# Sharing the low-part split of the normalised activations between GpSimd and VectorE in every half and stage, with a per-engine readiness semaphore

A Trainium2 kernel in raw Bass, reviewed for correctness before it was run.

## The reference

~~~python
import jax
import jax.numpy as jnp
from jax import lax
import numpy as np
D_MODEL = 1024
BATCH = 1
SEQ = 2048
DEPTH = 1
N_MIXERS = 4
N_HEADS = 16
HEAD_DIM = D_MODEL // N_HEADS
D_FF = ((8 * D_MODEL // 3 + 127) // 128) * 128
SHORT_CONV_K = 3
CONFORMER_K = 31
FFN_CONV_K = 3
FOX_Q_BLOCK = 128
MOBA_BLOCK = 256
MOBA_TOPK = 3
MOBA_Q_CHUNK = 64
ALIBI_MAX_EXP = 8.0
RMS_EPS = 1e-6
LN_EPS = 1e-5
NEG_INF = -1e30
kernel_name = 'hybrid_interleaved_conv_fox_moba_block'
def rmsnorm(x, g):
    xf = x.astype(jnp.float32)
    y = xf * lax.rsqrt(jnp.mean(xf * xf, axis=-1, keepdims=True) + RMS_EPS)
    return (y * g.astype(jnp.float32)).astype(x.dtype)
def layernorm(x, g, b):
    xf = x.astype(jnp.float32)
    xc = xf - jnp.mean(xf, axis=-1, keepdims=True)
    y = xc * lax.rsqrt(jnp.mean(xc * xc, axis=-1, keepdims=True) + LN_EPS)
    return (y * g.astype(jnp.float32) + b.astype(jnp.float32)).astype(x.dtype)
def causal_dwconv(x, w):
    k = w.shape[0]
    return lax.conv_general_dilated(
        x, w[:, None, :].astype(x.dtype), window_strides=(1,), padding=[(k - 1, 0)],
        dimension_numbers=('NWC', 'WIO', 'NWC'), feature_group_count=x.shape[-1])
def to_heads(t):
    b, s, _ = t.shape
    return t.reshape(b, s, N_HEADS, HEAD_DIM).transpose(0, 2, 1, 3)
def from_head_blocks(o):
    n, b, h, blk, dh = o.shape
    return o.transpose(1, 0, 3, 2, 4).reshape(b, n * blk, h * dh)
def alibi_slopes():
    return jnp.exp2(-ALIBI_MAX_EXP * jnp.arange(1, N_HEADS + 1, dtype=jnp.float32) / N_HEADS)
def short_conv_mixer(h, w_in, w_conv, w_out):
    b_gate, c_gate, xh = jnp.split(h @ w_in, 3, axis=-1)
    return (b_gate * causal_dwconv(c_gate * xh, w_conv)) @ w_out
def conformer_conv_mixer(h, w_in, w_dw, b_dw, ln_g, ln_b, w_out):
    a, g = jnp.split(h @ w_in, 2, axis=-1)
    u = causal_dwconv(a * jax.nn.sigmoid(g), w_dw) + b_dw
    return jax.nn.silu(layernorm(u, ln_g, ln_b)) @ w_out
def fox_attention(h, w_in, b_f, g_q, g_k, w_out):
    b, s, d = h.shape
    q, k, v, f_logit = jnp.split(h @ w_in, [d, 2 * d, 3 * d], axis=-1)
    q = rmsnorm(to_heads(q), g_q)
    k = rmsnorm(to_heads(k), g_k)
    v = to_heads(v)
    log_f = jax.nn.log_sigmoid((f_logit + b_f).astype(jnp.float32))
    cum_f = jnp.cumsum(log_f, axis=1).transpose(0, 2, 1)
    n_blk = s // FOX_Q_BLOCK
    q_blk = q.reshape(b, N_HEADS, n_blk, FOX_Q_BLOCK, HEAD_DIM).transpose(2, 0, 1, 3, 4)
    f_blk = cum_f.reshape(b, N_HEADS, n_blk, FOX_Q_BLOCK).transpose(2, 0, 1, 3)
    k_pos = jnp.arange(s)
    scale = HEAD_DIM ** -0.5
    def block(args):
        q_i, f_i, i = args
        q_pos = i * FOX_Q_BLOCK + jnp.arange(FOX_Q_BLOCK)
        logits = jnp.einsum('bhqd,bhkd->bhqk', q_i, k, preferred_element_type=jnp.float32) * scale
        logits = jnp.where(k_pos[None, :] <= q_pos[:, None],
                           logits + (f_i[..., :, None] - cum_f[:, :, None, :]), NEG_INF)
        p = jax.nn.softmax(logits, axis=-1)
        return jnp.einsum('bhqk,bhkd->bhqd', p.astype(v.dtype), v)
    o = lax.map(block, (q_blk, f_blk, jnp.arange(n_blk)))
    return from_head_blocks(o) @ w_out
def moba_attention(h, w_in, g_q, g_k, w_out):
    b, s, d = h.shape
    q, k, v = jnp.split(h @ w_in, 3, axis=-1)
    q = rmsnorm(to_heads(q), g_q)
    k = rmsnorm(to_heads(k), g_k)
    v = to_heads(v)
    n_kb = -(-s // MOBA_BLOCK)
    pad = ((0, 0), (0, 0), (0, n_kb * MOBA_BLOCK - s), (0, 0))
    kp = jnp.pad(k, pad)
    vp = jnp.pad(v, pad)
    k_blocks = kp.reshape(b, N_HEADS, n_kb, MOBA_BLOCK, HEAD_DIM)
    k_mean = jnp.mean(k_blocks.astype(jnp.float32), axis=3)
    kb_flat = k_blocks.reshape(b * N_HEADS, n_kb, MOBA_BLOCK, HEAD_DIM)
    vb_flat = vp.reshape(b * N_HEADS, n_kb, MOBA_BLOCK, HEAD_DIM)
    top_k = min(MOBA_TOPK, n_kb)
    slopes = alibi_slopes()[None, :, None, None]
    blk_ids = jnp.arange(n_kb)
    offs = jnp.arange(MOBA_BLOCK)
    scale = HEAD_DIM ** -0.5
    gather = jax.vmap(lambda blocks, ids: blocks[ids])
    def chunk(ci):
        q0 = ci * MOBA_Q_CHUNK
        own = q0 // MOBA_BLOCK
        q_pos = q0 + jnp.arange(MOBA_Q_CHUNK)
        qc = lax.dynamic_slice_in_dim(q, q0, MOBA_Q_CHUNK, axis=2)
        gate = jnp.einsum('bhqd,bhnd->bhqn', qc.astype(jnp.float32), k_mean)
        gate = jnp.where(blk_ids < own, gate, NEG_INF)
        _, sel = lax.top_k(gate, top_k)
        valid = sel < own
        ids = sel.reshape(b * N_HEADS, MOBA_Q_CHUNK * top_k)
        k_sel = gather(kb_flat, ids).reshape(b, N_HEADS, MOBA_Q_CHUNK, top_k, MOBA_BLOCK, HEAD_DIM)
        v_sel = gather(vb_flat, ids).reshape(b, N_HEADS, MOBA_Q_CHUNK, top_k, MOBA_BLOCK, HEAD_DIM)
        pos_sel = sel[..., None] * MOBA_BLOCK + offs
        s_sel = jnp.einsum('bhqd,bhqjkd->bhqjk', qc, k_sel, preferred_element_type=jnp.float32) * scale
        s_sel = s_sel - slopes[..., None] * (q_pos[:, None, None] - pos_sel).astype(jnp.float32)
        s_sel = jnp.where(valid[..., None], s_sel, NEG_INF).reshape(b, N_HEADS, MOBA_Q_CHUNK, top_k * MOBA_BLOCK)
        k_own = lax.dynamic_slice_in_dim(kp, own * MOBA_BLOCK, MOBA_BLOCK, axis=2)
        v_own = lax.dynamic_slice_in_dim(vp, own * MOBA_BLOCK, MOBA_BLOCK, axis=2)
        own_pos = own * MOBA_BLOCK + offs
        s_own = jnp.einsum('bhqd,bhkd->bhqk', qc, k_own, preferred_element_type=jnp.float32) * scale
        s_own = jnp.where(own_pos[None, :] <= q_pos[:, None],
                          s_own - slopes * (q_pos[:, None] - own_pos[None, :]).astype(jnp.float32), NEG_INF)
        p = jax.nn.softmax(jnp.concatenate([s_sel, s_own], axis=-1), axis=-1).astype(v.dtype)
        p_sel = p[..., :top_k * MOBA_BLOCK].reshape(b, N_HEADS, MOBA_Q_CHUNK, top_k, MOBA_BLOCK)
        p_own = p[..., top_k * MOBA_BLOCK:]
        return (jnp.einsum('bhqjk,bhqjkd->bhqd', p_sel, v_sel)
                + jnp.einsum('bhqk,bhkd->bhqd', p_own, v_own))
    o = lax.map(chunk, jnp.arange(s // MOBA_Q_CHUNK))
    return from_head_blocks(o) @ w_out
def conv_ffn(h, w_up, w_conv, w_down):
    u, g = jnp.split(h @ w_up, 2, axis=-1)
    return (jax.nn.silu(causal_dwconv(u, w_conv)) * g) @ w_down
def setup_inputs(seed: int = 0) -> dict:
    key = jax.random.key(seed)
    ks = iter(jax.random.split(key, 40))
    f32 = jnp.float32
    D = D_MODEL
    def w(shape, fan_in, mult=1.0):
        return jax.random.normal(next(ks), shape, f32) * (mult * fan_in ** -0.5)
    def gain(shape):
        return 1.0 + 0.02 * jax.random.normal(next(ks), shape, f32)
    def bias(shape):
        return 0.02 * jax.random.normal(next(ks), shape, f32)
    n_a, n_b, n_c, n_d = [len(range(m, DEPTH, N_MIXERS)) for m in range(N_MIXERS)]
    return {
        'x': jax.random.normal(next(ks), (BATCH, SEQ, D), f32),
        'c': jax.random.normal(next(ks), (BATCH, D), f32),
        'ln_mix_g': gain((DEPTH, D)),
        'ln_ffn_g': gain((DEPTH, D)),
        'ada_w': w((DEPTH, D, 6 * D), D, 0.5),
        'ada_b': bias((DEPTH, 6 * D)),
        'ffn_up': w((DEPTH, D, 2 * D_FF), D),
        'ffn_conv': w((DEPTH, FFN_CONV_K, D_FF), FFN_CONV_K),
        'ffn_down': w((DEPTH, D_FF, D), D_FF),
        'sc_in': w((n_a, D, 3 * D), D),
        'sc_conv': w((n_a, SHORT_CONV_K, D), SHORT_CONV_K),
        'sc_out': w((n_a, D, D), D),
        'cf_in': w((n_b, D, 2 * D), D),
        'cf_dw': w((n_b, CONFORMER_K, D), CONFORMER_K),
        'cf_dw_b': bias((n_b, D)),
        'cf_ln_g': gain((n_b, D)),
        'cf_ln_b': bias((n_b, D)),
        'cf_out': w((n_b, D, D), D),
        'fox_in': w((n_c, D, 3 * D + N_HEADS), D),
        'fox_bf': jax.random.uniform(next(ks), (n_c, N_HEADS), f32, 1.0, 4.0),
        'fox_qn': gain((n_c, HEAD_DIM)),
        'fox_kn': gain((n_c, HEAD_DIM)),
        'fox_out': w((n_c, D, D), D),
        'moba_in': w((n_d, D, 3 * D), D),
        'moba_qn': gain((n_d, HEAD_DIM)),
        'moba_kn': gain((n_d, HEAD_DIM)),
        'moba_out': w((n_d, D, D), D),
    }
def reference(x, c, ln_mix_g, ln_ffn_g, ada_w, ada_b, ffn_up, ffn_conv, ffn_down,
              sc_in, sc_conv, sc_out, cf_in, cf_dw, cf_dw_b, cf_ln_g, cf_ln_b, cf_out,
              fox_in, fox_bf, fox_qn, fox_kn, fox_out, moba_in, moba_qn, moba_kn, moba_out):
    cond = jax.nn.silu(c)
    for i in range(DEPTH):
        kind = i % N_MIXERS
        j = i // N_MIXERS
        mod = cond @ ada_w[i] + ada_b[i]
        sh1, sc1, gt1, sh2, sc2, gt2 = [m[:, None, :] for m in jnp.split(mod, 6, axis=-1)]
        h = rmsnorm(x, ln_mix_g[i]) * (1.0 + sc1) + sh1
        if kind == 0:
            y = short_conv_mixer(h, sc_in[j], sc_conv[j], sc_out[j])
        elif kind == 1:
            y = conformer_conv_mixer(h, cf_in[j], cf_dw[j], cf_dw_b[j], cf_ln_g[j], cf_ln_b[j], cf_out[j])
        elif kind == 2:
            y = fox_attention(h, fox_in[j], fox_bf[j], fox_qn[j], fox_kn[j], fox_out[j])
        else:
            y = moba_attention(h, moba_in[j], moba_qn[j], moba_kn[j], moba_out[j])
        x = x + gt1 * y
        h = rmsnorm(x, ln_ffn_g[i]) * (1.0 + sc2) + sh2
        x = x + gt2 * conv_ffn(h, ffn_up[i], ffn_conv[i], ffn_down[i])
    return x
_drawn_inputs = setup_inputs
def setup_inputs(seed=0):
    import zlib
    import numpy as np
    out = dict(_drawn_inputs(seed))
    spreads = {}
    factors = {'ln_mix_g': 4.511, 'ln_ffn_g': 39.138}
    for name, (base, spread) in spreads.items():
        noise = np.random.default_rng([zlib.crc32(name.encode()), seed]).standard_normal(out[name].shape)
        drawn = base * np.exp(spread * noise) if base else spread * noise
        out[name] = jnp.asarray(drawn.astype(out[name].dtype))
    for name, factor in factors.items():
        out[name] = (out[name] * factor).astype(out[name].dtype)
    return out
~~~

## The kernel before

This version passed the check below.

Parts that the change does not touch are left out, as marked.

~~~python
from contextlib import ExitStack
import concourse.bass as bass
from concourse import mybir
F32 = mybir.dt.float32
F32R = mybir.dt.float32r
BF16 = mybir.dt.bfloat16
ALU = mybir.AluOpType
ACT = mybir.ActivationFunctionType
P = 128
RMS_EPS = 1e-6
HALVES = 2
BLOCK = 512
KIB = 1024
def decoder_layer(nc, x, c, ln_mix_g, ln_ffn_g, ada_w, ada_b, ffn_up, ffn_conv, ffn_down,
                  sc_in, sc_conv, sc_out, out):
    _, SEQ, D = x.shape
    F = ffn_down.shape[1]
    SPAN = SEQ // HALVES
    NK = D // P
    NF = F // P
    NB = SPAN // BLOCK
    NT = SPAN // P
    TB = BLOCK // P
    GROUPS = NF // 2
    TAPS = 3
    assert NB == 2 and NK == 8 and D == 2 * BLOCK and NF % 2 == 0 and GROUPS % 2 == 1
    UB = 3 * NK
    UC = 2 * (NK // 2)
    UP = 4
    UE = 6 * (GROUPS - 1)
    UNITS = UB + UC + UP + UE + 2
    C0, P0, E0, L0 = UB, UB + UC, UB + UC + UP, UB + UC + UP + UE
    assert UNITS % 2 == 0 and UB % 6 == 0
    def slot_of(i):
        if i < C0:
            return i % 3
        return (3, 0, 1, 2)[i % 4] if i < P0 else (3, 2, 0, 1)[(i - P0) % 4]
    def occupant_of(i):
        j = i - 1
        while slot_of(j % UNITS) != slot_of(i):
            j -= 1
        return j
    x_t = x[0].rearrange("(t p) d -> t p d", p=P)
    out_t = out[0].rearrange("(t p) d -> t p d", p=P)
# ... lines 45 to 49 left out
    with ExitStack() as ctx:
        arena_base = (nc.sbuf_base + 63) // 64 * 64
        arena_bytes = 204 * KIB
        ctx.enter_context(nc.sbuf_tensor("arena", [P, (arena_bytes + 64) // 4], F32))
        at = [arena_base]
        def region(size):
            start = at[0]
            at[0] += (size + 31) // 32 * 32
            assert at[0] <= arena_base + arena_bytes, "arena"
            return start
        def place(name, shape, dt, offset):
            return nc.alloc_sbuf_tensor_at(name, shape, dt, offset=offset)
        h_hi = place("h_hi", [P, NB, NK, BLOCK], F32R, region(32 * KIB))
        h_lo_at = region(32 * KIB)
        h_lo = place("h_lo", [P, NB, NK, BLOCK], F32R, h_lo_at)
# ... lines 65 to 67 left out
        x1_at = region(32 * KIB)
        x1 = place("x1", [P, NT, D], F32, x1_at)
        Y_at = region(32 * KIB)
        y = place("y", [P, NK, SPAN], F32, Y_at)
# ... lines 72 to 94 left out
        V_ADA, V_C = 0, 6 * NK
        V_GM, V_GF = V_C + NK, V_C + 2 * NK
        V_SC = V_GF + NK
# ... lines 98 to 103 left out
        mod_tmp = place("mod_tmp", [P, NK], F32, region(32))
        sumsq = place("sumsq", [P, 4 * NT], F32, region(128))
        mean_sq = place("mean_sq", [P, 4 * NT], F32, region(128))
        rstd = place("rstd", [P, 4 * NT], F32, region(128))
        minus_half = place("minus_half", [P, 1], F32, region(32))
        m_halo = place("m_halo", [P, NK, 2], F32, region(NK * 8))
        u_halo = place("u_halo", [P, NF, 2], F32, region(NF * 8))
        ps = ctx.enter_context(nc.psum_tensor("ps", [P, 8, BLOCK], F32))
        def sem(name):
            return ctx.enter_context(nc.semaphore(name))
        vec_loaded, gate_bias_loaded = sem("vec_loaded"), sem("gate_bias_loaded")
        const_made, ident_zeroed = sem("const_made"), sem("ident_zeroed")
        vec_transposed, cols_made, cond_made = sem("vec_transposed"), sem("cols_made"), sem("cond_made")
        early_ada_loaded = [sem(f"early_ada_loaded{i}") for i in range(8)]
        ada_loaded = [sem(f"ada_loaded{i}") for i in range(8)]
        ada_used, mod_reduced, mod_made = sem("ada_used"), sem("mod_reduced"), sem("mod_made")
        mod_step = sem("mod_step")
        raw_loaded = [sem(f"raw_loaded{i}") for i in range(2)]
        w_hi_made, w_ready, w_used, gate_folded = sem("w_hi_made"), sem("w_ready"), sem("w_used"), sem("gate_folded")
        load_turns, split_turns = sem("load_turns"), sem("split_turns")
        x_staged = [sem(f"x_staged{i}") for i in range(NT)]
        squared, rstd_made, rstd_step = sem("squared"), sem("rstd_made"), sem("rstd_step")
        normed, transposed = sem("normed"), sem("transposed")
        modulated, modulated_act = sem("modulated"), sem("modulated_act")
        h_hi_made, h_ready = sem("h_hi_made"), sem("h_ready")
        early_transposed, early_hi_made, early_ready = sem("early_transposed"), sem("early_hi_made"), sem("early_ready")
        first_modulated = {"DVE": sem("first_modulated"), "ACT": sem("first_modulated_act")}
        first_lo_made = sem("first_lo_made")
        proj_done, c_copied, m_made = sem("proj_done"), sem("c_copied"), sem("m_made")
        m_tapped, conv_step, y_made = sem("m_tapped"), sem("conv_step"), sem("y_made")
        y_hi_made, y_split, y_used = sem("y_hi_made"), sem("y_split"), sem("y_used")
        mixer_done, mixer_scaled, x1_made = sem("mixer_done"), sem("mixer_scaled"), sem("x1_made")
        x1_loaded = [sem(f"x1_loaded{i}") for i in range(NB)]
        up_done, u_tapped, ffn_conv_step = sem("up_done"), sem("u_tapped"), sem("ffn_conv_step")
        convolved, silu_made, gated_made = sem("convolved"), sem("silu_made"), sem("gated_made")
        mid_hi_made, mid_ready = sem("mid_hi_made"), sem("mid_ready")
        down_done, down_added, out_stored = sem("down_done"), sem("down_added"), sem("out_stored")
        VECTORS = [("shift", 0), ("scale", 0), ("gate", 0), ("shift", 1), ("scale", 1), ("gate", 1)]
        def ada_place(p, k):
            return (k, 1) if p == 0 else (k % 4, 2 * p + k // 4)
        def ada_count(p, k):
            return 2 * NK + NK * (p - 1) + k
        def half_of_pair(t, f):
            return t[:, f * D:(f + 1) * D].rearrange("p (v n) -> p v n", v=2)
        def tile_index(h, stage, t):
            return 2 * NT * h + NT * stage + t
        def stage_of(stage, t):
            return (stage_h if t < TB else stage_y)[:, t % TB, :]
        def by_halves(h, stage, t):
            return h == 0 and stage == 0 and t < TB
        def mod_count(h, stage, t):
            return tile_index(h, stage, t) + 1 - TB
        def first_mod_owner(t, f):
            return "DVE" if (t, f) == (0, 1) else "ACT"
        def first_mod_count(t, f):
            return sum(first_mod_owner(u % TB, u // TB) == first_mod_owner(t, f) for u in range(TB * f + t + 1))
        def lo_shares(h, stage, t, early=False):
            if by_halves(h, stage, t):
                return (slice(0, 4), None) if early else (slice(4, 6), slice(6, 8))
            return (slice(0, 4), slice(4, 8)) if h == 0 and stage == 0 else (slice(0, NK), None)
        def bank_of(h, stage, t, k):
            if by_halves(h, stage, t):
                return (t if k < 4 else (1, 2, 3, 5)[t])
            if h == 0 and stage == 0:
                return ((2, 3), (1, 5))[t % 2][k // 4]
            return (4 if stage == 1 and t >= TB else 0) + 2 * (t % 2) + k // 4
        def proj_count(h, chunk, j, b, first=False):
            return 2 * 3 * NK * h + 2 * 3 * chunk + (3 * b + j if first else 2 * j + b) + 1
        def sum_bank(v):
            return 7 if v < 2 else 2
        ITEMS = NF * NB
        DOWNS = 2 * NT
        NEXT_A = (0, 1, 2, 3, 5, 6, 7)
        block = ctx.enter_context(nc.Block())
        @block.sync
        def _(sp):
# ... lines 180 to 192 left out
            def load_raw(r, src, n):
                if not (isinstance(n, int) and n < 2):
                    sp.wait_ge(w_ready, n - 1)
                    sp.sem_inc(load_turns, 1)
# ... lines 197 to 199 left out
            def sc_in_stripe(chunk, j):
                return sc_in_v[:, :, bass.ds(((j + 1) % 3) * D + chunk * P, P)]
            def up_stripe(chunk, j):
                return up_v[:, :, bass.ds(j * F + chunk * P, P)]
            def load_x(h, t):
                if h > 0 and t == 0:
                    sp.wait_ge(up_done, 2 * ITEMS * h)
                if h > 0 and t == TB:
                    sp.wait_ge(down_done, DOWNS * (GROUPS * h - 1))
                sp.dma_start(stage_of(0, t), x_t[NT * h + t]).then_inc(x_staged[t], 16)
            def load_b(U, pair):
                for j in range(6):
                    load_raw(j % 2, sc_in_stripe(2 * pair + j // 3, j % 3), U + 6 * pair + j)
            def load_residual(h, b):
                sp.dma_start(x1[:, TB * b:TB * b + TB, :],
                             x_t[NT * h + TB * b:NT * h + TB * b + TB].rearrange("t p d -> p t d")
                             ).then_inc(x1_loaded[b], 16)
            for h in range(HALVES):
                U = UNITS * h
                if h == 0:
# ... lines 220 to 234 left out
                    load_first_ada(1, range(6, NK))
                    for t in range(TB, NT):
                        load_x(h, t)
                    for i, v in enumerate((2, 5)):
# ... lines 239 to 257 left out
                else:
                    sp.wait_ge(out_stored, 16 * NT * h)
                load_residual(h, 0)
                for i in range(UC):
# ... lines 262 to 278 left out
                if h + 1 < HALVES:
# ... lines 280 to 282 left out
                    load_raw(1, sc_in_stripe(0, 1), U + UNITS + 1)
                    for t in range(TB, NT):
                        load_x(h + 1, t)
                for t in range(NT):
                    sp.wait_ge(down_added, DOWNS * (GROUPS * (h + 1) - 1) + 2 * t + 2 + 4)
                    sp.dma_start(out_t[NT * h + t], x1[:, t, :]).then_inc(out_stored, 16)
            sp.wait_ge(out_stored, 16 * NT * HALVES)
        @block.gpsimd
        def _(pool):
            pool.memset(ident[:], 0.0).then_inc(ident_zeroed, 1)
            pool.memset(ones[:], 1.0)
            pool.memset(minus_half[:], -0.5)
            pool.memset(m_halo[:], 0.0)
            pool.memset(u_halo[:], 0.0)
            pool.wait_ge(ident_zeroed, 1)
            pool.affine_select(out=ident[:], in_=ident[:], compare_op=ALU.not_equal, fill=1.0,
                               base=0, pattern=[[-1, P]], channel_multiplier=1).then_inc(const_made, 1)
            def split(n, n2, slot, used, gate=None):
                r, m = n2
                pool.wait_ge(raw_loaded[r], 16 * (m + 1))
                if used is not None:
                    pool.wait_ge(w_used, used)
                if gate is not None:
                    pool.tensor_tensor(raw[:, r, :], raw[:, r, :], gate_row[:, 1, :], ALU.mult).then_inc(gate_folded, 1)
                    pool.wait_ge(gate_folded, gate)
                pool.sem_inc(split_turns, 1)
                pool.tensor_scalar(w_hi[:, slot, :], raw[:, r, :], 1.0, 1.0, ALU.mult, ALU.mult).then_inc(w_hi_made, 1)
                pool.wait_ge(w_hi_made, n + 1)
                pool.tensor_tensor(w_lo[:, slot, :], raw[:, r, :], w_hi[:, slot, :].bitcast(F32),
                                   ALU.subtract).then_inc(w_ready, 1)
            def take_rstd(h, stage, t):
                i = tile_index(h, stage, t)
                pool.wait_ge(squared, i + 1)
                pool.tensor_scalar(mean_sq[:, i:i + 1], sumsq[:, i:i + 1], 1.0 / D, RMS_EPS,
                                   ALU.mult, ALU.add).then_inc(rstd_step, 1)
                pool.wait_ge(rstd_step, i + 1)
                pool.tensor_tensor(rstd[:, i:i + 1], mean_sq[:, i:i + 1], minus_half[:], ALU.pow).then_inc(rstd_made, 1)
            def norm(t):
                pool.wait_ge(rstd_made, t + 1)
                pool.tensor_scalar(stage_of(0, t), stage_of(0, t), rstd[:, t:t + 1], 1.0, ALU.mult, ALU.mult
                                   ).then_inc(normed, 1)
            def make_h_lo(h, stage, t, early=False):
                i = tile_index(h, stage, t)
                b, tt = divmod(t, TB)
                cut = slice(tt * P, tt * P + P)
                ks = lo_shares(h, stage, t, early)[0]
                pool.wait_ge(early_hi_made if early else h_hi_made, i + 1)
                if t >= TB:
                    pool.wait_ge(h_ready, i)
                    if h == 0 and stage == 0:
                        pool.wait_ge(first_lo_made, TB)
                pool.tensor_tensor(h_lo[:, b, ks, cut], stage_of(stage, t).rearrange("p (k n) -> p k n", k=NK)[:, ks],
                                   h_hi[:, b, ks, cut].bitcast(F32), ALU.subtract
                                   ).then_inc(early_ready if early else h_ready, 1)
            def split_at(U, i, extra=0, extra_raw=0, gate=None):
                o = occupant_of(i)
                used = None if U + o < 0 else U + o + 1 + extra
                split(U + i + extra, (i % 2, (U + i) // 2 + extra_raw), slot_of(i), used, gate)
            for h in range(HALVES):
                U = UNITS * h
                for t in range(TB):
                    take_rstd(h, 0, t)
                split_at(U, 0)
                split_at(U, 1)
                if h == 0:
                    for t in range(TB):
# ... lines 349 to 353 left out
                    for t in range(TB):
                        make_h_lo(h, 0, t)
                    for t in range(TB + 2, NT):
                        take_rstd(h, 0, t)
                        norm(t)
                else:
                    for t in range(TB):
                        make_h_lo(h, 0, t)
                        take_rstd(h, 0, TB + t)
                for t in range(TB, NT):
                    make_h_lo(h, 0, t)
                for i in range(3 if h == 0 else 2, 6):
                    split_at(U, i)
                with pool.Fori(0, NK // 2 - 1) as pair:
                    for i in range(6, 12):
                        split_at(U, i, 6 * pair, 3 * pair)
# ... lines 370 to 385 left out
                split_at(U, P0 + 3)
                for t in range(TB + 1, NT):
                    make_h_lo(h, 1, t)
                if h == 0:
                    pool.wait_ge(mod_made, len(VECTORS))
                folded = 2 * GROUPS * h
                with pool.Fori(0, (GROUPS - 1) // 2) as g2:
                    for j in range(12):
                        e, i = divmod(j, 6)
                        split_at(U, E0 + j, 12 * g2, 6 * g2,
                                 gate=folded + 4 * g2 + 2 * e + i - 4 + 1 if i >= 4 else None)
                for i in range(2):
                    split_at(U, L0 + i, gate=folded + 2 * (GROUPS - 1) + i + 1)
        @block.scalar
        def _(act):
            def square(h, stage, t):
                i = tile_index(h, stage, t)
                if stage == 0:
                    act.wait_ge(x_staged[t], 16 * (h + 1))
                    src = stage_of(stage, t)
                else:
                    act.wait_ge(x1_made, 2 * NT * h + NT + t + 1)
                    src = x1[:, t, :]
                if i > 0:
                    act.wait_ge(squared, i)
                act.activation(square_out[:], src, ACT.Square, accum_out=sumsq[:, i:i + 1]).then_inc(squared, 1)
            def norm(h, stage, t):
                i = tile_index(h, stage, t)
                act.wait_ge(rstd_made, i + 1)
                src = stage_of(stage, t) if stage == 0 else x1[:, t, :]
                act.activation(stage_of(stage, t), src, ACT.Copy, scale=rstd[:, i:i + 1]).then_inc(normed, 1)
            def modulate(h, stage, t, early=False):
                i = tile_index(h, stage, t)
                ks = range(NK // 2, NK)
                done = modulated_act
# ... lines 421 to 429 left out
            def stage_b(h, chunk, first=False):
                N = NB * NK * h
# ... lines 432 to 451 left out
            def ffn_item(h, q, qe, chunk, chunk_e, b, par, j):
                Q = ITEMS * h + q + qe
# ... lines 454 to 489 left out
            for h in range(HALVES):
# ... lines 491 to 521 left out
                if h + 1 < HALVES:
# ... lines 523 to 525 left out
                    for t in range(1, TB):
                        modulate(h + 1, 0, t)
                        norm(h + 1, 0, TB + t - 1)
                        square(h + 1, 0, TB + t)
                    norm(h + 1, 0, NT - 1)
                    for t in range(TB, NT):
                        modulate(h + 1, 0, t)
        @block.vector
        def _(dve):
            def add_product(ada_sum, tile, k, n):
                if k == 0:
                    dve.tensor_scalar(ada_sum, tile, cond[:, k:k + 1], None, ALU.mult).then_inc(ada_used, 1)
                else:
                    dve.wait_ge(ada_used, n)
# ... lines 540 to 552 left out
            def first_mod_vectors(f):
                ks = slice(f * NK // 2, (f + 1) * NK // 2)
                shift, scale = (ps[:, sum_bank(0), (2 * f + v) * 4:(2 * f + v + 1) * 4] for v in range(2))
                dve.wait_ge(mod_reduced, f + 1)
# ... lines 557 to 577 left out
            def modulate(h, stage, t, early=False):
                i = tile_index(h, stage, t)
                ks, made = range(NK // 2), range(NK)
                halves = by_halves(h, stage, t)
# ... lines 582 to 591 left out
                if len(ks):
                    op.then_inc(first_modulated["DVE"] if halves else modulated, 1)
                b, tt = divmod(t, TB)
                if halves:
                    f = 0 if early else 1
                    dve.wait_ge(first_modulated[first_mod_owner(t, f)], first_mod_count(t, f))
                else:
                    dve.wait_ge(modulated, mod_count(h, stage, t))
                    dve.wait_ge(modulated_act, mod_count(h, stage, t))
                made = slice(made[0], made[-1] + 1)
                dve.tensor_copy(h_hi[:, b, made, tt * P:tt * P + P],
                                dst.rearrange("p (k n) -> p k n", k=NK)[:, made]
                                ).then_inc(early_hi_made if early else h_hi_made, 1)
                lo = lo_shares(h, stage, t, early)[1]
                if lo is not None:
                    dve.wait_ge(h_hi_made, i + 1)
                    if t == TB:
                        dve.wait_ge(h_ready, TB)
                        dve.wait_ge(first_lo_made, TB)
                    dve.tensor_tensor(h_lo[:, b, lo, tt * P:tt * P + P], dst.rearrange("p (k n) -> p k n", k=NK)[:, lo],
                                      h_hi[:, b, lo, tt * P:tt * P + P].bitcast(F32), ALU.subtract).then_inc(first_lo_made, 1)
            def stage_b(h, chunk, first=False, last=False):
                N = NB * NK * h
                def tap(w):
                    return cols[:, bass.ds(V_SC + w * NK + chunk, 1)]
                def yb(b):
                    return y[:, bass.ds(chunk, 1), b * BLOCK:(b + 1) * BLOCK].rearrange("p a n -> p (a n)")
                halo = m_halo[:, bass.ds(chunk, 1), :].rearrange("p a n -> p (a n)")
                dve.tensor_copy(m[:, 0:2], halo)
                for b in range(NB):
                    dve.wait_ge(c_copied, N + NB * chunk + b + 1)
                    dve.wait_ge(proj_done, proj_count(h, chunk, 1, b, first))
                    dve.tensor_tensor(m[:, 2 + b * BLOCK:2 + (b + 1) * BLOCK], ps[:, 6 + b, :], c_copy[:, b, :],
                                      ALU.mult).then_inc(m_made, 1)
                for b in range(NB):
                    dve.wait_ge(m_tapped, N + NB * chunk + b + 1)
# ... lines 628 to 642 left out
            def make_y_lo(h, n):
                grp, s = n // 4 % 2, n % 4
                dve.wait_ge(y_hi_made, 16 * h + n + 1)
                dve.tensor_tensor(y_lo[:, n % 2], y[:, 2 * s:2 * s + 2, grp * BLOCK:(grp + 1) * BLOCK],
                                  y_hi[:, n % 2].bitcast(F32), ALU.subtract).then_inc(y_split, 1)
            def residual(h, group):
                dh, grp = divmod(group, 2)
                cut = slice(dh * BLOCK, (dh + 1) * BLOCK)
                if h == 0 and group == 0:
                    dve.wait_ge(mod_made, len(VECTORS))
                if dh == 0:
# ... lines 654 to 663 left out
            def ffn_item(h, q, qe, chunk, chunk_e, b, par, j):
                Q = ITEMS * h + q + qe
# ... lines 666 to 668 left out
                def tap(w):
                    return cols[:, bass.ds(V_FC + w * NF + ce, 1)]
                dve.wait_ge(u_tapped, Q + 1)
                dve.scalar_tensor_tensor(out=g, in0=us[:, j, 1 + b * BLOCK:1 + (b + 1) * BLOCK], scalar=tap(1),
# ... lines 673 to 679 left out
                dve.wait_ge(mid_hi_made, Q + 1)
                cut = slice(b * BLOCK, (b + 1) * BLOCK)
                dve.tensor_tensor(mid_lo[par][:, j, cut], g, mid_hi[par][:, j, cut].bitcast(F32),
                                  ALU.subtract).then_inc(mid_ready, 1)
            def add_down(h, g, ge, next_a=False):
                N = DOWNS * (GROUPS * h + g + ge)
                for r in range(DOWNS):
                    t, dh = divmod(r, 2)
                    cut = slice(dh * BLOCK, (dh + 1) * BLOCK)
                    dve.wait_ge(down_done, N + r + 1)
                    dve.tensor_tensor(x1[:, t, cut], ps[:, 4 + r % 4, :], x1[:, t, cut], ALU.add).then_inc(down_added, 1)
                    if next_a and dh == 1 and t in NEXT_A:
                        modulate(h + 1, 0, NEXT_A.index(t))
            dve.sem_inc(down_added, 4)
# ... lines 694 to 706 left out
            dve.wait_ge(mod_made, 2)
            for t in range(NT):
                modulate(0, 0, t)
            for h in range(HALVES):
# ... lines 711 to 720 left out
                else:
                    dve.wait_ge(out_stored, 16 * NT * h)
                    with dve.Fori(0, NK - 1) as chunk:
                        stage_b(h, chunk)
                stage_b(h, NK - 1, last=True)
                for n in range(2, 16):
                    make_y_lo(h, n)
                    if n % 4 == 0 and n > 0:
                        residual(h, n // 4 - 1)
                for t in range(TB):
# ... lines 731 to 746 left out
                if h + 1 < HALVES:
                    for t in range(len(NEXT_A), NT):
                        modulate(h + 1, 0, t)
        @block.tensor
        def _(pe):
            def products(bank, pairs, start=True, stop=True, gone=(), first_done=None):
                last = len(pairs) - 1
                gone = list(gone)
                for i, ((s_hi, s_lo), (v_hi, v_lo)) in enumerate(pairs):
                    a = pe.matmul(ps[:, bank, :], s_hi, v_hi, start=start and i == 0, stop=False)
                    b = pe.matmul(ps[:, bank, :], s_hi, v_lo, start=False, stop=False)
                    op = pe.matmul(ps[:, bank, :], s_lo, v_hi, start=False, stop=stop and i == last)
                    if i == 0:
                        for done, signal in zip((a, b), gone):
                            done.then_inc(signal, 1)
                        if first_done is not None:
                            op.then_inc(first_done, 1)
                return op
            def project(slot, b, bank, gone=(), ks=range(NK)):
                return products(bank, [((w_hi[:, slot, k * P:(k + 1) * P], w_lo[:, slot, k * P:(k + 1) * P]),
                                        (h_hi[:, b, k, :], h_lo[:, b, k, :])) for k in ks],
                                ks[0] == 0, ks[-1] == NK - 1, gone=gone)
            def transpose_tile(h, stage, t, early=False):
                i = tile_index(h, stage, t)
                src = stage_of(stage, t)
                pe.wait_ge(normed, i + 1)
                ks = range(NK)
                if by_halves(h, stage, t):
                    ks = range(NK // 2) if early else range(NK // 2, NK)
                    if not early:
                        pe.wait_ge(first_modulated["ACT"], first_mod_count(min(t + 1, TB - 1), 0))
                if stage == 1 and t == TB:
                    pe.wait_ge(x1_made, 16 * h + 16)
                before = [u for u in range(t) if bank_of(h, stage, u, NK - 1) == bank_of(h, stage, t, NK - 1)]
                if h == 0 and stage == 0 and t == TB:
                    pe.wait_ge(first_modulated["ACT"], first_mod_count(2, 1))
                elif h == 0 and stage == 0 and t == TB + 1:
                    pe.wait_ge(first_modulated["DVE"], first_mod_count(0, 1))
                    pe.wait_ge(first_modulated["ACT"], first_mod_count(TB - 1, 1))
                elif before:
                    pe.wait_ge(modulated, mod_count(h, stage, before[-1]))
                    pe.wait_ge(modulated_act, mod_count(h, stage, before[-1]))
                for k in ks:
                    op = pe.transpose(ps[:, bank_of(h, stage, t, k), (k % 4) * P:(k % 4 + 1) * P],
                                      src[:, k * P:(k + 1) * P], ident[:])
                op.then_inc(early_transposed if early else transposed, 1)
            def first_reduce_mod(f):
                pe.wait_ge(ada_used, NK * (f + 1))
                for v in range(2):
                    for k in range(NK // 2):
                        at = (2 * f + v) * 4 + k
                        op = pe.matmul(ps[:, sum_bank(0), at:at + 1], ada_sum[:, f * D:(f + 1) * D][:, v * BLOCK + k * P:v * BLOCK + (k + 1) * P],
                                       ones[:, 0:1], start=True, stop=True)
                op.then_inc(mod_reduced, 1)
            def reduce_mod(v):
                part = ada_sum[:, v % 2 * D:(v % 2 + 1) * D]
                pe.wait_ge(ada_used, ada_count(v // 2, NK))
                if v > 2:
                    pe.wait_ge(mod_made, v)
                if VECTORS[v][0] == "gate":
                    for i in range(2):
                        op = pe.matmul(ps[:, sum_bank(v) + i, :], ones[:], part[:, i * BLOCK:(i + 1) * BLOCK],
# ... lines 809 to 813 left out
                op.then_inc(mod_reduced, 1)
            def first_chunk():
                early, late = range(NK // 2), range(NK // 2, NK)
                banks = (4, 6, 0)
                for t in range(TB):
                    transpose_tile(0, 0, t)
                pe.wait_ge(early_ready, TB)
                pe.wait_ge(w_ready, 1)
                project(0, 0, banks[0], ks=early)
                first_reduce_mod(1)
                pe.wait_ge(w_ready, 2)
                project(1, 0, banks[1], ks=early)
                pe.wait_ge(w_ready, 3)
                project(2, 0, banks[2], ks=early)
                transpose_tile(0, 0, TB)
                pe.wait_ge(first_lo_made, TB)
                pe.wait_ge(h_ready, TB)
                for j in range(3):
                    transpose_tile(0, 0, TB + 1 + j)
                    project(j, 0, banks[j], ks=late).then_inc(proj_done, 1)
                pe.wait_ge(first_lo_made, NT)
                pe.wait_ge(h_ready, NT)
                for j in range(3):
                    project(j, 1, banks[j] + 1, (w_used,) if j > 0 else ()).then_inc(proj_done, 1)
            def stage_b(h, chunk, first=False):
                N = NB * NK * h
                free = (c_copied, m_made, y_made)
                for j in range(3):
                    pe.wait_ge(w_ready, UNITS * h + 3 * chunk + j + 1)
                    for b in range(NB):
                        if first and j == 0:
                            pe.wait_ge(h_ready, tile_index(h, 0, TB * b + TB - 1) + 1)
                            if b == 0:
                                pe.wait_ge(down_added, DOWNS * GROUPS * h + 4)
                        if not first:
                            pe.wait_ge(free[j], N + NB * (chunk - 1) + b + 1)
                        gone = (w_used,) if b == 0 else ()
                        project(j, b, (4, 6, 0)[j] + b, gone).then_inc(proj_done, 1)
            def mixer_step(h, n):
                dh, grp, s = n // 8, n // 4 % 2, n % 4
                slot = slot_of(C0 + 4 * dh + s)
                gone = [y_used] if n > 0 else [w_used]
                if n > 0 and (n - 1) // 4 % 2 == 1:
                    gone.append(w_used)
                if grp == 0:
                    pe.wait_ge(w_ready, UNITS * h + C0 + 4 * dh + s + 1)
                pe.wait_ge(y_split, 16 * h + n + 1)
                for i in range(TB):
                    if s == 0 and n > 0:
                        pe.wait_ge(x1_made, 16 * h + n - TB + i + 1)
                    cut = slice(i * P, (i + 1) * P)
                    op = products(4 + i, [((y_hi[:, n % 2, kk, cut], y_lo[:, n % 2, kk, cut]),
                                           (w_hi[:, slot, kk * BLOCK:(kk + 1) * BLOCK],
# ... lines 867 to 870 left out
            def up_part(h, q, qe, i, ie, j, b, gone):
                if j == 0 and q >= 2:
                    pe.wait_ge(gated_made, ITEMS * h + q + qe - 1)
                if b == 0:
                    pe.wait_ge(w_ready, UNITS * h + i + ie + 1)
                project(slot_of(i), b, 2 * (q % 2) + j, (w_used,) if gone else ()).then_inc(up_done, 1)
            def down(h, g, ge, i, ie, par, next_a=False):
                N = DOWNS * (GROUPS * h + g + ge)
# ... lines 879 to 881 left out
                for r in range(DOWNS):
                    t, dh = divmod(r, 2)
                    cut = slice(t * P, (t + 1) * P)
                    pe.wait_ge(down_added, N + r + 1)
                    products(4 + r % 4, [((mid_hi[par][:, j, cut], mid_lo[par][:, j, cut]),
                                          (w_hi[:, slots[j], dh * BLOCK:(dh + 1) * BLOCK],
                                           w_lo[:, slots[j], dh * BLOCK:(dh + 1) * BLOCK])) for j in range(2)],
                             gone=(w_used,) if r == 0 else (),
                             first_done=w_used if r == DOWNS - 1 else None).then_inc(down_done, 1)
                    if next_a and dh == 1 and t in NEXT_A:
                        if t == NEXT_A[0]:
                            pe.wait_ge(gated_made, ITEMS * (h + 1))
# ... lines 894 to 905 left out
            for h in range(HALVES):
# ... lines 907 to 913 left out
                            reduce_mod(chunk + 2)
                    with pe.Fori(4, NK) as chunk:
                        stage_b(h, chunk)
                else:
                    stage_b(h, 0, True)
                    with pe.Fori(1, NK) as chunk:
                        stage_b(h, chunk)
                for n in range(14):
                    mixer_step(h, n)
                transpose_tile(h, 1, 0)
                transpose_tile(h, 1, 1)
                mixer_step(h, 14)
                transpose_tile(h, 1, 2)
                transpose_tile(h, 1, 3)
                mixer_step(h, 15)
                pe.wait_ge(h_ready, tile_index(h, 1, TB - 1) + 1)
                up_part(h, 0, 0, P0, 0, 0, 0, True)
                transpose_tile(h, 1, TB)
                up_part(h, 0, 0, P0 + 1, 0, 1, 0, False)
                transpose_tile(h, 1, TB + 1)
                transpose_tile(h, 1, TB + 2)
                up_part(h, 1, 0, P0 + 2, 0, 0, 0, False)
                transpose_tile(h, 1, TB + 3)
                up_part(h, 1, 0, P0 + 3, 0, 1, 0, False)
                pe.wait_ge(h_ready, tile_index(h, 1, NT - 1) + 1)
                for i in range(4):
                    up_part(h, 2 + i // 2, 0, P0 + i, 0, i % 2, 1, i > 0)
                with pe.Fori(0, (GROUPS - 1) // 2) as g2:
                    for e in range(2):
                        for i in range(4):
                            b = i % 2
                            unit = E0 + 6 * e + 2 * (i // 2)
                            up_part(h, 4 + 4 * e + i, 8 * g2, unit, 12 * g2, 0, b, b == 0)
                            up_part(h, 4 + 4 * e + i, 8 * g2, unit + 1, 12 * g2, 1, b, b == 1)
                        down(h, e, 2 * g2, E0 + 6 * e + 4, 12 * g2, e)
                down(h, GROUPS - 1, 0, L0, 0, 0, h + 1 < HALVES)
                if h + 1 < HALVES:
                    for t in range(len(NEXT_A), NT):
                        transpose_tile(h + 1, 0, t)
_INS = ['x', 'c', 'ln_mix_g', 'ln_ffn_g', 'ada_w', 'ada_b', 'ffn_up', 'ffn_conv', 'ffn_down', 'sc_in', 'sc_conv', 'sc_out']
def kernel(**inputs):
# ... lines 955 to 960 left out
    for name in _INS:
        a = _np.ascontiguousarray(inputs[name])
        arrays[f"in_{name}_dram"] = a
        args.append(nc.dram_tensor(f"in_{name}_dram", a.shape, _mybir.dt.from_np(a.dtype), kind="ExternalInput").ap())
    shape = inputs["x"].shape
    args.append(nc.dram_tensor("out_0_dram", shape, _mybir.dt.float32, kind="ExternalOutput").ap())
    decoder_layer(nc, *args)
    r = _run(nc, [arrays], core_ids=[0])
    return r.results[0]["out_0_dram"]
~~~

## The change

The kernel splits the modulated activations into a rounded high part and a low remainder for float32r matmuls. Until now VectorE took a share of the remainder only in the first stage of the first half, and GpSimd did all of it elsewhere. The change gives k-tiles 0 to 3 to GpSimd and 4 to 7 to VectorE for every tile outside the opening block, which keeps its own split. `first_lo_made` becomes `h_ready_dve`, a running count per tile like `h_ready`, and TensorE waits for both through one helper, `wait_h`.

~~~diff
--- before.py
+++ after.py
@@ -124,12 +124,12 @@
         x_staged = [sem(f"x_staged{i}") for i in range(NT)]
         squared, rstd_made, rstd_step = sem("squared"), sem("rstd_made"), sem("rstd_step")
         normed, transposed = sem("normed"), sem("transposed")
         modulated, modulated_act = sem("modulated"), sem("modulated_act")
-        h_hi_made, h_ready = sem("h_hi_made"), sem("h_ready")
+        h_hi_made = sem("h_hi_made")
+        h_ready, h_ready_dve = sem("h_ready"), sem("h_ready_dve")
         early_transposed, early_hi_made, early_ready = sem("early_transposed"), sem("early_hi_made"), sem("early_ready")
         first_modulated = {"DVE": sem("first_modulated"), "ACT": sem("first_modulated_act")}
-        first_lo_made = sem("first_lo_made")
         proj_done, c_copied, m_made = sem("proj_done"), sem("c_copied"), sem("m_made")
         m_tapped, conv_step, y_made = sem("m_tapped"), sem("conv_step"), sem("y_made")
         y_hi_made, y_split, y_used = sem("y_hi_made"), sem("y_split"), sem("y_used")
         mixer_done, mixer_scaled, x1_made = sem("mixer_done"), sem("mixer_scaled"), sem("x1_made")
@@ -159,9 +159,9 @@
             return sum(first_mod_owner(u % TB, u // TB) == first_mod_owner(t, f) for u in range(TB * f + t + 1))
         def lo_shares(h, stage, t, early=False):
             if by_halves(h, stage, t):
                 return (slice(0, 4), None) if early else (slice(4, 6), slice(6, 8))
-            return (slice(0, 4), slice(4, 8)) if h == 0 and stage == 0 else (slice(0, NK), None)
+            return slice(0, 4), slice(4, 8)
         def bank_of(h, stage, t, k):
             if by_halves(h, stage, t):
                 return (t if k < 4 else (1, 2, 3, 5)[t])
             if h == 0 and stage == 0:
@@ -328,10 +328,9 @@
                 ks = lo_shares(h, stage, t, early)[0]
                 pool.wait_ge(early_hi_made if early else h_hi_made, i + 1)
                 if t >= TB:
                     pool.wait_ge(h_ready, i)
-                    if h == 0 and stage == 0:
-                        pool.wait_ge(first_lo_made, TB)
+                    pool.wait_ge(h_ready_dve, tile_index(h, stage, TB))
                 pool.tensor_tensor(h_lo[:, b, ks, cut], stage_of(stage, t).rearrange("p (k n) -> p k n", k=NK)[:, ks],
                                    h_hi[:, b, ks, cut].bitcast(F32), ALU.subtract
                                    ).then_inc(early_ready if early else h_ready, 1)
             def split_at(U, i, extra=0, extra_raw=0, gate=None):
@@ -605,12 +604,12 @@
                 lo = lo_shares(h, stage, t, early)[1]
                 if lo is not None:
                     dve.wait_ge(h_hi_made, i + 1)
                     if t == TB:
-                        dve.wait_ge(h_ready, TB)
-                        dve.wait_ge(first_lo_made, TB)
+                        dve.wait_ge(h_ready, i)
+                        dve.wait_ge(h_ready_dve, i)
                     dve.tensor_tensor(h_lo[:, b, lo, tt * P:tt * P + P], dst.rearrange("p (k n) -> p k n", k=NK)[:, lo],
-                                      h_hi[:, b, lo, tt * P:tt * P + P].bitcast(F32), ALU.subtract).then_inc(first_lo_made, 1)
+                                      h_hi[:, b, lo, tt * P:tt * P + P].bitcast(F32), ALU.subtract).then_inc(h_ready_dve, 1)
             def stage_b(h, chunk, first=False, last=False):
                 N = NB * NK * h
                 def tap(w):
                     return cols[:, bass.ds(V_SC + w * NK + chunk, 1)]
@@ -789,8 +788,11 @@
                 for k in ks:
                     op = pe.transpose(ps[:, bank_of(h, stage, t, k), (k % 4) * P:(k % 4 + 1) * P],
                                       src[:, k * P:(k + 1) * P], ident[:])
                 op.then_inc(early_transposed if early else transposed, 1)
+            def wait_h(h, stage, t):
+                pe.wait_ge(h_ready, tile_index(h, stage, t) + 1)
+                pe.wait_ge(h_ready_dve, tile_index(h, stage, t) + 1)
             def first_reduce_mod(f):
                 pe.wait_ge(ada_used, NK * (f + 1))
                 for v in range(2):
                     for k in range(NK // 2):
@@ -825,15 +827,13 @@
                 project(1, 0, banks[1], ks=early)
                 pe.wait_ge(w_ready, 3)
                 project(2, 0, banks[2], ks=early)
                 transpose_tile(0, 0, TB)
-                pe.wait_ge(first_lo_made, TB)
-                pe.wait_ge(h_ready, TB)
+                wait_h(0, 0, TB - 1)
                 for j in range(3):
                     transpose_tile(0, 0, TB + 1 + j)
                     project(j, 0, banks[j], ks=late).then_inc(proj_done, 1)
-                pe.wait_ge(first_lo_made, NT)
-                pe.wait_ge(h_ready, NT)
+                wait_h(0, 0, NT - 1)
                 for j in range(3):
                     project(j, 1, banks[j] + 1, (w_used,) if j > 0 else ()).then_inc(proj_done, 1)
             def stage_b(h, chunk, first=False):
                 N = NB * NK * h
@@ -841,9 +841,9 @@
                 for j in range(3):
                     pe.wait_ge(w_ready, UNITS * h + 3 * chunk + j + 1)
                     for b in range(NB):
                         if first and j == 0:
-                            pe.wait_ge(h_ready, tile_index(h, 0, TB * b + TB - 1) + 1)
+                            wait_h(h, 0, TB * b + TB - 1)
                             if b == 0:
                                 pe.wait_ge(down_added, DOWNS * GROUPS * h + 4)
                         if not first:
                             pe.wait_ge(free[j], N + NB * (chunk - 1) + b + 1)
@@ -925,18 +925,18 @@
                 mixer_step(h, 14)
                 transpose_tile(h, 1, 2)
                 transpose_tile(h, 1, 3)
                 mixer_step(h, 15)
-                pe.wait_ge(h_ready, tile_index(h, 1, TB - 1) + 1)
+                wait_h(h, 1, TB - 1)
                 up_part(h, 0, 0, P0, 0, 0, 0, True)
                 transpose_tile(h, 1, TB)
                 up_part(h, 0, 0, P0 + 1, 0, 1, 0, False)
                 transpose_tile(h, 1, TB + 1)
                 transpose_tile(h, 1, TB + 2)
                 up_part(h, 1, 0, P0 + 2, 0, 0, 0, False)
                 transpose_tile(h, 1, TB + 3)
                 up_part(h, 1, 0, P0 + 3, 0, 1, 0, False)
-                pe.wait_ge(h_ready, tile_index(h, 1, NT - 1) + 1)
+                wait_h(h, 1, NT - 1)
                 for i in range(4):
                     up_part(h, 2 + i // 2, 0, P0 + i, 0, i % 2, 1, i > 0)
                 with pe.Fori(0, (GROUPS - 1) // 2) as g2:
                     for e in range(2):
~~~

## The check

The check is the build for the chip, then a run in the instruction-level simulator with its race detector on. The run must end, and the outputs must be finite and agree with the reference within bounds. The ways it can end:

A. it passes
B. a data race: two accesses to the same memory (SBUF, PSUM or DRAM) that nothing orders, a PSUM bank conflict among them
C. a semaphore race: a wait that different increments can meet, or an increment or clear that is not ordered with a wait and can change what the wait sees
D. deadlock or hang: instructions wait on each other for ever, whether the build finds the cycle, the simulator stops, or the run times out
E. NaN or inf turns up in an output or on the way
F. wrong values: finite, but they differ from the reference by more than the check allows
G. a read of memory that was never written or still holds another tile's data, or an access out of bounds
H. the build refuses the kernel: no space, an operand or instruction that the hardware rules do not allow, or a check of the builder such as low-precision accumulation
I. the chip stops the program with an error

## The review, before the run

**Counts.** `tile_index` is 16h + 8·stage + t.
- GpSimd raises `h_ready` once per non-early tile. The early passes raise `early_ready`.
- VectorE raises `h_ready_dve` once per non-early tile. Early calls return `None` as VectorE's share, and the later pass over tiles 0 to 3 does `slice(6, 8)` and increments.
- Both therefore stand at `tile_index + 1` after a tile, eight per stage and 32 at the end.
- `wait_h(0, 0, 3)` asks for 4 and `wait_h(0, 0, 7)` for 8, the same values as the old waits. Stage 1 of half 0 asks for 12 and 16; half 1 asks for 20, 24, 28 and 32.
- Each semaphore has a single incrementing engine, so no wait can be met by the wrong increment.

**Readers of `h_lo`.** TensorE reads it in `first_chunk`, `stage_b` and `up_part`.
- `first_chunk` has both waits before the late k-tiles and before block 1.
- `stage_b(h, 0, True)` calls `wait_h` per block at j == 0, and later j follow in program order.
- The block-0 `up_part` calls follow `wait_h(h, 1, TB - 1)`, and the block-1 calls follow `wait_h(h, 1, NT - 1)`. No shown old wait on `h_ready` alone remains in TensorE.

**Operands of the new VectorE subtract.**
- The upper k-tiles of the stage tile come from ScalarE, and `dve.wait_ge(modulated_act, ...)` precedes the copy.
- `h_hi` is VectorE's own output. The Trainium skill's VectorE page warns that same-engine read-after-write is not safe unaided; `dve.wait_ge(h_hi_made, i + 1)` covers it.
- Shapes, the float32r output and the bitcast match the instruction already used for half 0, tiles 4 to 7.

**Reuse of the stage buffer.** The waits at `t >= TB` suggest that block 1 of `h_lo` overlays `stage_h`; the placement is not shown.
- Under that reading a block-1 write must follow every read of stage tiles 0 to 3.
- GpSimd waits for its own `h_ready` and for `h_ready_dve` at `tile_index(h, stage, TB)`: 4, 12, 20, 28.
- VectorE at t == TB waits for both at i, the same numbers. Later tiles follow in program order.
- The `stage_h` reload waits for all of that half's `up_done`, behind both `wait_h` calls. The `stage_y` reload waits for `down_done`, later still.
- ScalarE's stage-1 `norm` follows `rstd_made`, `squared` and `x1_made`, hence VectorE work after these reads.

**Old contents of `h_lo`.** VectorE writes after a transpose that TensorE issued behind the last projection of the previous use. The `h_hi` copy relies on the same order.

**Deadlock.** The new edges between GpSimd and VectorE are VectorE waiting on GpSimd at tile 4 and GpSimd waiting on VectorE's tile 3.
- In stage 1, TensorE issues `transpose_tile(h, 1, TB)` only after `wait_h(h, 1, TB - 1)`, so VectorE's wait is already met.
- In the next half's stage 0, VectorE's tile 4 needs ScalarE's tile-4 modulate, which follows `norm(h + 1, 0, NT - 1)`. That needs `take_rstd` of tile 7, which GpSimd issues after `make_h_lo` of tile 3. VectorE was already behind that point.
- GpSimd gets there: splitting units 0 and 1 needs `w_used` at U − 3 and U − 2, which the first matmul of the last `down` satisfies.
- GpSimd's new wait concerns VectorE's tile 3, which precedes the tile-4 `h_hi_made` it also needs.

**Rest.** No PSUM bank changes hands. The semaphore total is unchanged. Each `h_lo` element is the same subtraction, so numerics hold.

**Least trust.** VectorE's new stage-1 writes to `h_lo` block 0, while `mixer_step(h, 14)` and `(h, 15)` still run, deserve the least. If mixer scratch shared that memory, GpSimd's old program order might have hidden it. But `make_h_lo` for t < TB waits only for `h_hi_made`. Splitting `P0 + 1` needs `up_part` of P0, which needs `h_ready` of tile 3, so that split cannot have come earlier. The old GpSimd write had almost the same freedom and passed.

A 87%, B 5%, C 1%, D 3%, E 0.5%, F 1.5%, G 0.5%, H 1%, I 0.5%

Forecast: A

## The result

The version passed the check.

## Why

**One count per tile on each engine.** With NT = 8, `tile_index` is 16h + 8·stage + t.
- In VectorE's `modulate`, the subtract ending in `.then_inc(h_ready_dve, 1)` runs once for each non-early call. The early calls get `None` from `lo_shares`.
- GpSimd raises `h_ready` once for each non-early `make_h_lo`.
- Both stand at 8, 16, 24 and 32 at the stage ends, which is what `wait_h` asks for with `tile_index(h, stage, t) + 1`. Each semaphore has one incrementing engine.

**TensorE's reads of `h_lo`.** Once k-tiles 4 to 7 belong to VectorE, `h_ready` alone no longer means a tile is complete. `wait_h` therefore replaces the old pair of waits in `first_chunk`, and the single waits in `stage_b` and before the `up_part` calls. Had one single wait stayed, matmuls could have read upper k-tiles before VectorE wrote them, for example stage 1 using stage 0's remainders. That is not run.

**VectorE's operands.** Both were already guarded for the opening stage. ScalarE's upper half of the stage tile is behind `dve.wait_ge(modulated_act, ...)`. The rounded part is behind `dve.wait_ge(h_hi_made, i + 1)`.

**Block 1 against the stage buffer.** The waits at tile 4 fit a layout in which `h_lo` block 1 shares memory with `stage_h`; the placement is not shown.
- Under that layout, `dve.wait_ge(h_ready, i)` and `pool.wait_ge(h_ready_dve, tile_index(h, stage, TB))` make each engine wait until the other has read tiles 0 to 3. Their values are 4, 12, 20 and 28.
- A small slip would have been to keep the constant `TB`. It is right only for the first stage; afterwards a wait for 4 is already met and orders nothing. Indirect chains might still have ordered the accesses, so whether that slip would have failed is not run.

**Old contents.** The matmuls in `products` that read `h_lo` sit beside those that read `h_hi` for the same tile. VectorE's copy into `h_hi` already had to follow the previous use, and the new subtract comes after that copy in the same call.

**No deadlock.** TensorE's added wait needs VectorE to finish a `modulate` call whose `h_hi_made` was already needed upstream of `h_ready`. Two cross-engine waits remain.
- GpSimd's wait is in `make_h_lo` of tiles 4 to 7, first at tile 4, and its holder is VectorE's tile 3 subtract, which lies earlier in VectorE's code than the tile 4 copy GpSimd also waits for.
- VectorE's wait is in `modulate` of tile 4, and its holder is GpSimd's `make_h_lo` of tile 3, which comes before GpSimd's `make_h_lo` of tile 4. Of VectorE's `modulate` calls it needs those of tiles 0 to 3; in half 1 it also stands behind the weight splits the review traced and earlier `take_rstd` calls. In stage 1, TensorE's `transpose_tile(h, 1, TB)` already stands behind `wait_h(h, 1, TB - 1)`.

**Numbers.** Every element is still the stage value minus its rounded part, on the disjoint slices that `lo_shares` gives.

**What the evidence does not settle.** The pass does not show which waits are necessary and which are covered by other chains. No timing is shown, so the gain from sharing the work is open.

## On a chip

A pass leaves the timing open: the Trainium skill's "SBUF — State Buffer" page says a VectorE instruction with two SBUF inputs contends with a GpSimd instruction that reads SBUF, and the two halves of this split are such a pair. Whether both engines give the same bits on the chip for a float32r output is shown by nothing here.

## The review in hindsight

The forecast was right. The deciding step was counting `h_ready` and `h_ready_dve` separately through both halves. The review then checked that the tile 4 waits use `tile_index` (4, 12, 20, 28) instead of the old constant.

The place it trusted least, VectorE's stage-1 writes to block 0 during the last mixer steps, was handled well. It showed that the split of `P0 + 1` needs `up_part` of P0, and so could not have protected the old GpSimd write.

One argument is weaker than it need be. "hence VectorE work after these reads" rests on VectorE's program order. The hazard there is a write after a read, so the review's warning about a read after a write does not bear on it. The firmer chain is in the code: `wait_h`, in `first_chunk` for half 0 and in `stage_b` for half 1, needs `h_ready_dve` through tile 7, and the mixer and `x1_made` come only after those projections.

The deadlock section does not argue TensorE's added wait by itself. The new increment lies in the `modulate` call whose `h_hi_made` was already required, so that wait needs nothing beyond the end of that call.

## What to carry to other kernels

When one producer's work is divided between two engines, visit every reader of the buffer and make sure each is ordered after both engines' writes to the part it reads. When a guard written for the first stage is widened to all stages, recompute its threshold for each one, because on a running count a constant that was right once is already met later and then orders nothing. Where the outputs may overlay the inputs, each producer must also wait for the other's reads. On VectorE, keep a wait between an instruction and a following one that reads its result, since the Trainium skill's "VectorE: DVE Perf Modes" page reports stale reads without it.
